# A change to a kernel

A Trainium2 kernel in raw Bass. Each change is traced through the code before it is run; then its result is given, and at the end why.

## The inputs

From the reference program:

~~~python
D_MODEL = 1024
BATCH = 1
SEQ = 1024
DEPTH = 1
GRID_W = 64
CTX_LEN = 256
N_MIXERS = 4
D_MIX = D_MODEL
D_GROUP = D_MIX // N_MIXERS
CHUNK = 64
SHORT_CONV = 3
N_DIR = 2
EPS = 1e-6
N_MOD = 6
GLA_HEADS = 4
GLA_DK = D_GROUP // (2 * GLA_HEADS)
GLA_DV = D_GROUP // GLA_HEADS
GLA_RANK = 16
GLA_TAU = 16.0
HY_ORDER = 2
HY_EMB = 33
HY_BANDS = (HY_EMB - 1) // 2
HY_FILTER_HIDDEN = 64
HY_DECAY_TARGET = 1e-2
HY_FAST_DECAY = 0.3
HY_SLOW_DECAY = 1.5
MB_HEADS = 4
MB_HEADDIM = D_GROUP // MB_HEADS
MB_STATE = 128
MB_GROUPS = 2
MB_CONV_CH = D_GROUP + 2 * MB_GROUPS * MB_STATE
DN_HEADS = 4
DN_DK = D_GROUP // DN_HEADS
DN_DV = D_GROUP // DN_HEADS
N_EXPERTS = 16
EC_CAPACITY = 2
D_EXPERT = 1024
GLA_COLS = 2 * GLA_HEADS * GLA_DK + 2 * D_GROUP + N_DIR * GLA_RANK
HY_COLS = (HY_ORDER + 1) * D_GROUP
MB_COLS = D_GROUP + MB_CONV_CH + N_DIR * MB_HEADS
DN_COLS = 4 * D_GROUP + 2 * N_DIR * DN_HEADS
D_IN_PROJ = GLA_COLS + HY_COLS + MB_COLS + DN_COLS
F32 = jnp.float32
~~~

The reference program's inputs, by name, type and shape:

~~~text
x: float32 [1, 1024, 1024]
c: float32 [1, 1024]
ctx: float32 [1, 256, 1024]
c_ctx: float32 [1024]
w_mod: float32 [1, 1024, 6144]
b_mod: float32 [1, 6144]
norm_g: float32 [1, 4, 1024]
w_in: float32 [1, 1024, 3640]
w_out: float32 [1, 1024, 1024]
gla_w2: float32 [1, 2, 16, 128]
gla_b: float32 [1, 2, 128]
gla_norm: float32 [1, 256]
hy_conv_w: float32 [1, 3, 768]
hy_conv_b: float32 [1, 768]
hy_w1: float32 [1, 33, 64]
hy_b1: float32 [1, 64]
hy_w2: float32 [1, 64, 64]
hy_b2: float32 [1, 64]
hy_w3: float32 [1, 64, 64]
hy_b3: float32 [1, 64]
hy_w4: float32 [1, 64, 1024]
hy_freq: float32 [1, 3, 64]
hy_d: float32 [1, 2, 256]
mb_conv_w: float32 [1, 3, 768]
mb_conv_b: float32 [1, 768]
mb_a_log: float32 [1, 2, 4]
mb_dt_bias: float32 [1, 2, 4]
mb_d: float32 [1, 4]
mb_norm: float32 [1, 256]
dn_conv_w: float32 [1, 3, 768]
dn_a_log: float32 [1, 2, 4]
dn_dt_bias: float32 [1, 2, 4]
dn_norm: float32 [1, 256]
moe_router: float32 [1, 1024, 16]
moe_w_gate: float32 [1, 16, 1024, 1024]
moe_w_up: float32 [1, 16, 1024, 1024]
moe_w_down: float32 [1, 16, 1024, 1024]
~~~

## The kernel

This version passes the check below. Parts that the changes do not touch are left out, as marked.

~~~python
import math
from collections import namedtuple
from contextlib import contextmanager
import numpy as np
import concourse.bass as bass
from concourse import mybir
F32 = mybir.dt.float32
F32R = mybir.dt.float32r
U32 = mybir.dt.uint32
ACT = mybir.ActivationFunctionType
ALU = mybir.AluOpType
AX = mybir.AxisListType
P = 128
D = 1024
KD = D // P
SEQ, CTX = 1024, 256
TOK = SEQ + CTX
CT, LT = CTX // P, SEQ // P
# ... lines 19 to 32 left out
NE = 16
# ... lines 34 to 36 left out
BANK = 512
# ... lines 38 to 45 left out
    low = (j <= c).astype(f)
# ... lines 47 to 64 left out
        offs, at = {}, 0
# ... lines 66 to 71 left out
BASE = SEQ // CLASSES
BT = BASE // P
def class_tokens(t):
    return CLASSES * P * (t % BT) + t // BT
BY_CLASS = np.concatenate([np.arange(r, SEQ, CLASSES) for r in range(CLASSES)])
# ... lines 77 to 79 left out
    half = np.stack([np.cos(th * (n + 0.5)), np.sin(th * (n + 0.5))]).astype(np.float32)[:, BY_CLASS]
    m = 4 * np.arange(BASE, dtype=np.float64)[:, None]
    taps = np.stack([np.stack([f(th * (m + at)) for at in (0, 2)]) for f in (np.cos, np.sin)]).astype(np.float32)
    turn = np.stack([np.cos(th[0]), np.sin(th[0]), -np.sin(th[0])]).astype(np.float32).reshape(3, BT, P)
# ... lines 84 to 95 left out
    (tab, _), (gla_tab, _) = tables()
    half, half_t, taps, turn = dft_tables()
# ... lines 98 to 100 left out
    def __init__(self, nc, at, end=SBUF_END):
        self.nc, self.at, self.end = nc, at, end
    def take(self, name, shape, dtype=F32):
        n = int(np.prod(shape[1:])) * 4
        t = self.nc.alloc_sbuf_tensor_at(name, list(shape), dtype, offset=self.at)
        self.at += (n + 31) // 32 * 32
        assert self.at <= self.end, (name, self.at, self.end)
        return t
# ... lines 109 to 137 left out
STAGES = []
@contextmanager
def Stage(nc, name, sems):
# ... lines 141 to 144 left out
    if not STAGES:
        STAGES.append(nc.alloc_semaphore("stage_ended"))
# ... lines 147 to 149 left out
        n, _, ring = n.partition("*")
# ... lines 151 to 153 left out
    block = Programs(nc, STAGES[0], 5 * (len(STAGES) - 1))
# ... lines 155 to 158 left out
def keep_busy(nc, S, bank, count):
    for _ in range(count):
        nc.tensor.matmul(S.ps[:, bank, 0:256], S.t("ident"), S.tab[:, 0:256], start=True, stop=True)
XB, PIECE_K = 10, 2
# ... lines 163 to 169 left out
        xt = [(plan if b >= 6 else over).take(f"x_tile{b}", [P, D]) for b in range(XB)]
        low = Plan(nc, S.yT_at, S.hT_at)
# ... lines 172 to 174 left out
        ss = low.take("x_sum", [P, T, 3])
# ... lines 176 to 320 left out
            def turn(t):
                pe.wait_ge(s.xs_done, t + 1)
                if t >= 2:
                    pe.wait_ge(s.evac_a, t - 1)
                    pe.wait_ge(s.evac_v, t - 1)
                for k in range(KD):
                    last = nc.tensor.transpose(S.ps[:, 6 * (t % 2) + k // 4, (k % 4) * P:(k % 4 + 1) * P],
                                               xn[t % 2][:, k::KD], S.t("ident"))
                last.then_inc(s.tr, 1)
# ... lines 330 to 352 left out
                    nc.tensor.transpose(S.ps[:, 7, 0:72], prow[:, :], S.t("ident")[0:72, 0:72]).then_inc(s.pcols_t, 1)
# ... lines 354 to 393 left out
def project_conv(nc, S, A, name, blocks, plan, norm, side, ctx=True, weights=None, later=False, part=None, ring=None, w=None, w_low=None,
                 act_at=None):
# ... lines 396 to 411 left out
        turned = {i: sum(len(groups[j]) for j in toks if j < i) + sum(n for j, n in side.extra.items() if j <= i)
                  for i in toks}
        side.first = {j: turned[j - 1] + len(groups[j - 1]) for j in side.extra}
        side.base = base
        @s.block.sync
        def _(sp):
            side.load(s, sp)
# ... lines 419 to 421 left out
        def _(pool):
            for b in range(2):
                last = nc.gpsimd.memset(line[b][:, 0:1], 0.0)
                last = nc.gpsimd.memset(line[b][:, 257:259], 0.0)
                last = nc.gpsimd.memset(line[b][:, 1283:1284], 0.0)
            last.then_inc(s.zeroed, 1)
# ... lines 428 to 673 left out
    def __init__(self, nc, S, o, gate, weight, gate_first, out, sq, stat, colmajor, banks, extra=None,
                 ready=False):
        self.ready = ready
        self.nc, self.S, self.o, self.gate, self.gate_first, self.out = nc, S, o, gate, gate_first, out
        self.w = weight
        self.sq, self.st, self.colmajor, self.banks, self.extra = sq, stat, colmajor, banks, extra
        self.held = {bank: g + 1 for g, bank in enumerate(banks)}
    def act(self, s, act):
        nc, st = self.nc, self.st
# ... lines 683 to 687 left out
        S = self.S
# ... lines 689 to 700 left out
        nc, o, sq, st, gate = self.nc, self.o, self.sq, self.st, self.gate
# ... lines 702 to 724 left out
        S = self.S
# ... lines 726 to 757 left out
    high = lambda k, x: h_high[k].rearrange("p a b -> p (a b)")[:, x.start - CTX:x.stop - CTX]
# ... lines 759 to 768 left out
        low = Plan(nc, S.yT_at, S.hT_at)
# ... lines 770 to 809 left out
        def _(pool):
            nc.gpsimd.memset(lr[32:33, :], 1.0).then_inc(s.ones, 1)
            pool.wait_ge(s.ones, 1)
            nc.gpsimd.memset(w2[:, :, :], 0.0).then_inc(s.w2, 1)
            pool.wait_ge(s.w_hi, 1)
            nc.gpsimd.tensor_tensor(S.w_low[:, :, 0:P], S.w[:, :, 0:P], cm_hi[0][:, :, :].bitcast(F32), ALU.subtract
                                    ).then_inc(s.w_lo_p, 1)
            for k in range(4, KD):
                pool.wait_ge(s.full_v, KD + k + 1)
                low_half(nc.gpsimd, k, HALVES[1]).then_inc(s.lo_p, 1)
# ... lines 820 to 1057 left out
            ch(nc.vector.tensor_scalar(mrow[:, 0, :], mrow[:, 0, :], S.t("ident")[0:4, 1:2], None, ALU.add))
            nc.vector.tensor_tensor(mrow[:, 0, :], mrow[:, 0, :], mrow[:, 1, :], ALU.mult).then_inc(s.rows_done, 1)
    plan.at = mark
    with Stage(nc, "gla_s", "cum exps prep_v prep_p attn masked o kv s_use s_ch o_out cleared split moved chain") as s:
        ex = [plan.take(f"gla_exp{b}", [P, 258]) for b in range(3)]
# ... lines 1063 to 1071 left out
        low = Plan(nc, S.yT_at, S.yT_at + 2 * SEQ * 4)
# ... lines 1073 to 1077 left out
        def _(sp):
            for k in range(1, 5):
                sp.dma_start(S.mb_high[k].bitcast(F32), h_high[k].bitcast(F32)).then_inc(s.moved, 16)
            load_weights(sp, S, A, MB0, MB_COLS - 8)
            sp.wait_ge(s.moved, 16 * 4)
# ... lines 1083 to 1202 left out
            def take(m):
                _, st, d, t = U[m]
                dve.wait_ge(s.o, m + 1 - NX)
                add_output(nc, dve, s, S.ps[:, 4 + m % 2, 0:DG], o, st, d, t, s.o_out)
# ... lines 1207 to 1218 left out
    first = st < T - st + 1
# ... lines 1220 to 1236 left out
        self.nc, self.S, self.dt, self.ga, self.cu, self.eu = nc, S, dt, ga, cu, eu
# ... lines 1238 to 1262 left out
        nc, ab = self.nc, self.abs
# ... lines 1264 to 1296 left out
    xt = plan.take("mb_x", [P, T, DG])
# ... lines 1298 to 1313 left out
    blocks = []
# ... lines 1315 to 1317 left out
        blocks.append(dict(col=256 + b * P, tap=24 + b, step=6, bias=42 + b, silu=True, colmajor=True, cm=cm, tok=tok,
                           latents=b >= 4))
    for b in range(2):
        blocks.append(dict(col=b * P, plain=True, colmajor=True, cm=None, tok=z[:, :, b * P:(b + 1) * P], latents=True))
    project_conv(nc, S, A, "mb_c", blocks, Plan(nc, small, small + 4 * 5152), norm, gates, part=S.mb_high, ring=ring,
                 w=S.w, w_low=S.w_low, act_at=S.stage_at + 3 * T * DG * 4)
    plan.at = mark
# ... lines 1325 to 1479 left out
    S.mb_y = nc.alloc_sbuf_tensor_at("mb_y", [P, 2, SEQ], F32, offset=S.stage_at + T * DG * 4)
# ... lines 1481 to 1488 left out
def deltanet(nc, S, A, norm):
# ... lines 1490 to 1506 left out
    blocks = []
    for b in range(6):
        tok = (qt, kt, vt)[b // 2][:, :, (b % 2) * P:(b % 2 + 1) * P]
        blocks.append(dict(col=b * P, tap=48 + b, step=6, bias=None, silu=True, colmajor=False, cm=None, tok=tok,
                           latents=b < 2))
# ... lines 1512 to 1515 left out
    low = Plan(nc, S.w_at, S.stage_at)
# ... lines 1517 to 1539 left out
        _, st, d, _ = U[n]
# ... lines 1541 to 1550 left out
        _, st, d, _ = U[n]
        at = st // 4 * P * 1024 + blocks_at(st, d) * 1024
# ... lines 1553 to 1564 left out
        at = st // 4 * P * 1024 + blocks_at(st, d) * 1024
# ... lines 1566 to 1583 left out
    def substitute(ops, ch, first=0, end=DB - 1):
# ... lines 1585 to 1605 left out
            def store(n):
                b = n % DN_RING
                sp.wait_ge(s.mt, n + 1)
                if n < NX:
                    sp.dma_start(A["dn_ma"][n, :, 0:512], MA[b][:, 0, :, :].rearrange("p h c -> p (h c)")
                                 ).then_inc(ma_st[b], 16)
                    return
                sp.wait_ge(s.at, lat(n))
                sp.dma_start(A["dn_ma"][n], MA[b][:, :, :, :].rearrange("p a h c -> p (a h c)")).then_inc(ma_st[b], 16)
            def blocks(n):
                sp.wait_ge(s.mt, n + 1)
                store_blocks(sp, n, MA[n % DN_RING], ma_st[n % DN_RING])
# ... lines 1618 to 1657 left out
                    last = nc.tensor.transpose(S.ps[:, 6, p * P:(p + 1) * P], Kb[n % 2][:, p * P:(p + 1) * P], S.t("ident"))
# ... lines 1659 to 1757 left out
            def turned(n):
                dve.wait_ge(s.kbt, n + 1)
                nc.vector.tensor_copy(KbT[n % 2][:, :, :].rearrange("p a c -> p (a c)"), S.ps[:, 6, 0:DG]).then_inc(s.kbc, 1)
# ... lines 1761 to 1802 left out
    with Stage(nc, "dn_s", "p5 p_sb pd tb dt rhs y yc z zc dz x tr wt ws vn qo ke kv s_new av o_out zero taken sub d_st chain "
# ... lines 1804 to 1852 left out
        def _(pool):
            pc = Chain(pool, s.pchain)
            for g in (1, 2):
                if g > 1:
                    pool.wait_ge(s.d_st, 16 * (g - 1))
                pc(clear(nc.gpsimd, pc))
                pool.wait_ge(g_in, gathered(g))
                take_blocks(nc.gpsimd).then_inc(s.taken, 1)
                pool.wait_ge(s.taken, g)
                substitute(nc.gpsimd, pc).then_inc(s.sub, 1)
        @s.block.tensor
        def _(pe):
            def p5(st, d):
# ... lines 1866 to 1873 left out
                D = (B1, B2)[d][i]
# ... lines 1875 to 1878 left out
            def pd(st, d):
# ... lines 1880 to 1884 left out
                D = (B2, B1)[d][i]
# ... lines 1886 to 2047 left out
        def _(dve):
# ... lines 2049 to 2053 left out
            def turned(st, d):
                n, t, b, i = unit(st, d)
                dve.wait_ge(bd_in[i], 64 * (st // 2 + 1))
                nc.vector.transpose(flat(B2[i]), flat(B1[i])).then_inc(s.tb, 1)
# ... lines 2058 to 2134 left out
    S.norm_end, S.hy_w = og_end, hy_w
# ... lines 2136 to 2138 left out
def gate_product(nc, S, out, t):
    c0, half = (CT + t) * P, slice(t % 2 * P, t % 2 * P + P)
    for k in range(KD):
        high, low = S.dn_high[k][:, t // 2, half], S.h_low[:, k, c0:c0 + P]
        nc.tensor.matmul(out, high, S.dn_wg_high[:, k, :], start=(k == 0), stop=False)
        nc.tensor.matmul(out, low, S.dn_wg_high[:, k, :], start=False, stop=False)
        last = nc.tensor.matmul(out, high, S.dn_wg_low[:, k, :], start=False, stop=(k == KD - 1))
    return last
class DeltaGates(Side):
# ... lines 2148 to 2150 left out
        self.nc, self.S, self.A, self.qt, self.kt, self.qT, self.kT = nc, S, A, qt, kt, qT, kT
# ... lines 2152 to 2155 left out
        self.ss = small.take("dn_norms", [P, 3, T + LT, HEADS])
# ... lines 2157 to 2170 left out
    def start_act(self, s, act):
        nc, ab = self.nc, self.abs
# ... lines 2173 to 2191 left out
    def unit_rows(self, ch, x, at, n, done):
        nc, ss = self.nc, self.ss
# ... lines 2194 to 2197 left out
    def k_squares(self, s, dve, ch, b):
        nc, half = self.nc, self.kt[:, :, b * P:(b + 1) * P]
# ... lines 2200 to 2202 left out
    def dve(self, s, dve, ch, i):
        nc, eu, be, ss = self.nc, self.eu, self.be, self.ss
# ... lines 2205 to 2232 left out
    def act(self, s, act, i):
        nc, ss = self.nc, self.ss
# ... lines 2235 to 2246 left out
    def pe(self, s, pe, i):
        nc, S, ident = self.nc, self.S, self.S.t("ident")
# ... lines 2249 to 2300 left out
class FilterLayers(Side):
# ... lines 2302 to 2305 left out
        self.nc, self.A, self.at = nc, A, plan.at
# ... lines 2307 to 2316 left out
        self.end = plan.at
# ... lines 2318 to 2344 left out
    def taps(self, n):
        bank = 6 - 2 * (n % 2)
        for q in range(2):
            r, lt = self.rows(q), self.order[n]
# ... lines 2349 to 2385 left out
def hyena(nc, S, A, norm):
    plan = Plan(nc, S.stage_at)
    v = plan.take("hy_v", [P, LT, DG])
    x1 = plan.take("hy_x1", [P, LT, DG])
    mark = plan.at
    blocks = []
# ... lines 2392 to 2394 left out
        blocks.append(dict(col=b * P, tap=b, step=6, bias=18 + b, silu=False, colmajor=False, cm=cm, tok=tok,
                           by_class=True))
    side = FilterLayers(nc, A, Plan(nc, S.norm_end))
    side.ps = S.ps
# ... lines 2399 to 2402 left out
    side.order = ORDER_T
# ... lines 2404 to 2407 left out
    low = Plan(nc, S.hT_at, S.stage_at)
    taps = low.take("hy_taps", [P, LT, 2, 2, DG])
    fwd = low.take("hy_fwd", [P, 2, LT, BASE])
# ... lines 2411 to 2414 left out
    high = plan.at
# ... lines 2416 to 2425 left out
    fwd_in, y_back = nc.alloc_semaphore("hy_fwd_in"), nc.alloc_semaphore("hy_y_back")
    w_out_in = nc.alloc_semaphore("out_w_in")
    S.w_out = Plan(nc, S.hT_at + KD * D * 4, S.stage_at).take("w_out", [P, KD, D])
# ... lines 2429 to 2431 left out
    with Stage(nc, "hy_f", "tables turn_in d_in centre conv_1 conv_2 x2 taps tapped first skipped mixed even odd copied turned added_even "
# ... lines 2433 to 2441 left out
        turn = plan.take("hy_turn", [P, 3, BT])
# ... lines 2443 to 2457 left out
        def _(pe):
# ... lines 2459 to 2465 left out
            def even(b):
# ... lines 2467 to 2558 left out
        def _(act):
            last = blocks[-1]
            at = last["tap"] + last["step"]
            nc.scalar.activation(conv[:, LAT_AT:1283], line[:, LAT_AT:1283], ACT.Identity,
                                 bias=S.pcols[:, last["bias"]:last["bias"] + 1], scale=S.pcols[:, at:at + 1]).then_inc(s.centre, 1)
# ... lines 2564 to 2566 left out
            for b in range(BT):
# ... lines 2568 to 2576 left out
                for j, w in enumerate((2, 2, 1, 1)):
                    last = nc.scalar.activation(tu[:, j, :], S.ps[:, 4 + j, :], ACT.Copy, scale=turn[:, w, b:b + 1])
                last.then_inc(s.turned, 1)
# ... lines 2580 to 2596 stand in the diff
        p2 = plan.take("hy_p2", [P, CLASSES, 2, P])
        ab = plan.take("hy_ab", [P, 2, 2, P])
        cd = plan.take("hy_cd", [P, 2, 2, P])
        ev = plan.take("hy_odd", [P, 2, 2, P])
# ... lines 2601 to 2607 stand in the diff
                sp.dma_start(inv[:, q, :, :], A["dft_inv"][q].rearrange("(t p) k -> p t k", p=P)).then_inc(s.tab, 16)
            sp.wait_ge(s.fwd, 4 * BT - 2)
            load_out(sp, 0)
            sp.wait_ge(w_out_in, 32)
            sp.wait_ge(y_back, 16 * len(KEPT))
        @s.block.tensor
        def _(pe):
# ... lines 2615 to 2623 left out
            def inverse(u):
# ... lines 2625 to 2632 left out
                for r in range(CLASSES):
                    bank, at = 4 + r // 2, (r % 2) * 256
                    first, end = b == 0 and r % 2 == 0, b == BT - 1 and r % 2 == 1
                    if o == 0:
                        for h in range(2):
                            nt = BT * r + h
                            for q in range(2):
                                last = nc.tensor.matmul(S.ps[:, bank, at + h * P:at + h * P + P],
                                                        inv[:, q, b, nt * P:(nt + 1) * P], W[:, g, b, r, q, :],
                                                        start=first and h == q == 0, stop=end and h == q == 1)
                    else:
                        for q in range(2):
                            last = nc.tensor.matmul(S.ps[:, bank, at:at + BASE], W[:, g, b, r, q, :],
                                                    inv[:, q, b, r * BASE:(r + 1) * BASE],
# ... lines 2647 to 2683 stand in the diff
            def put(j):
                act.wait_ge(s.part, j + 1)
                nc.scalar.activation(S.part[j][:, :], S.ps[:, 6:8, :].rearrange("p a b -> p (a b)"), ACT.Copy).then_inc(s.put, 1)
            for u, o, g, b in UNITS:
                if u >= 2:
                    act.wait_ge(s.odd_half, u - 1)
                if u:
# ... lines 2691 to 2716 stand in the diff
                u, o, g, b = UNITS[u]
                dve.wait_ge(s.even, u + 1)
                if u >= 2:
                    dve.wait_ge(s.fwd, u - 1)
# ... lines 2721 to 2774 left out
    SPENT.extend([fwd_in, win_in, y_back, w_out_in] + S.hy_w)
HALF_AT = 32
KEPT = (0, 1, 4, 5)
PART = (1, 3, 5, 7)
def project_out(nc, S, A):
# ... lines 2780 to 2796 stand in the diff
    rc = low.take("row_cols", [P, 2, KD])
    rs = low.take("router_scaled", [P, 2, KD, NE])
# ... lines 2799 to 2804 stand in the diff
        def tile_cols(x, t):
            return x[:, :, t * P:(t + 1) * P]
        @s.block.sync
        def _(sp):
            sp.dma_start(rt[:, :, :], A["moe_router"][0].rearrange("(k p) n -> p k n", p=P)).then_inc(s.r_in, 16)
            for j in range(2):
                sp.dma_start(rr[KD * j:KD * j + KD, :], A["rows"][1 + j, :].rearrange("(k p) -> k p", p=P)).then_inc(s.rr_in, 16)
# ... lines 2812 to 2816 left out
            for t in range(LT + 1):
# ... lines 2818 to 2821 left out
                if t >= 1:
# ... lines 2823 to 2825 left out
                    if u < ADDED:
                        sp.wait_ge(s.x1d, u + 1)
                        sp.dma_start(A["out"][0, u * P:(u + 1) * P, :], x1[:, u, :]).then_inc(S.x_out, 16)
            for b in range(2):
                sp.wait_ge(s.h2s[b], 16 * LT // 2)
# ... lines 2831 to 2851 stand in the diff
                pe.wait_ge(s.ht_v, t)
            for k in range(KD):
                if k == 0 and t == LT - 1:
                    pe.wait_ge(s.x1h, 1)
                elif k == 0 or k == KD // 2 and t == LT - 1:
                    pe.wait_ge(s.x1d, t + 1)
                last = nc.tensor.transpose(S.ps[:, 4 + k // 4, (k % 4) * P:(k % 4 + 1) * P],
                                           x1[:, t, k * P:(k + 1) * P], S.t("ident"))
                if k % 4 == 3:
                    last.then_inc(s.tr, 1)
        def router(pe, t):
            if t >= 1:
                pe.wait_ge(s.lgd, t)
            else:
                pe.wait_ge(s.shifted, 1)
            for k in range(KD):
                if k % 4 == 0:
                    pe.wait_ge((s.ht_a, s.ht_v)[k // 4], t + 1)
                last = nc.tensor.matmul(S.ps[:, 6, 0:NE], hT[:, k, :], rs[:, 0, k, :], start=(k == 0), stop=(k == KD - 1))
            last.then_inc(s.lg, 1)
        def turned(pe, t):
            pe.wait_ge(s.af, t + 1)
            if t >= 1:
# ... lines 2875 to 2896 stand in the diff
            pe.wait_ge(s.rs, 2)
# ... lines 2898 to 2927 stand in the diff
            nc.scalar.activation(st[:, t, 1:2], st[:, t, 0:1], ACT.Sqrt, bias=S.eps[:, 0:1], scale=1.0 / D
                                 ).then_inc(s.rt, 1)
        def square_x(act, t):
            act.wait_ge(s.x1d, t + 1)
            nc.scalar.activation(S.junk[:, :], x1[:, t, :], ACT.Square, accum_out=st[:, t, 3:4]).then_inc(s.ss2, 1)
            act.wait_ge(s.ss2, t + 1)
            nc.scalar.activation(st[:, t, 4:5], st[:, t, 3:4], ACT.Sqrt, bias=S.eps[:, 0:1], scale=1.0 / D
                                 ).then_inc(s.rt2, 1)
# ... lines 2936 to 2969 stand in the diff
            for x in sm:
                ch(nc.vector.memset(x[:, NE:HALF_AT], 0.0))
# ... lines 2972 to 2980 stand in the diff
            dve.wait_ge(s.r_in, 16)
            for j in range(2):
                nc.vector.tensor_tensor(rs[:, j, :, :], rt[:, :, :], rc[:, j, :].unsqueeze(2).to_broadcast([P, KD, NE]), ALU.mult
                                        ).then_inc(s.rs, 1)
            dve.wait_ge(s.rows_in, 48)
            def logits(u):
                dve.wait_ge(s.lg, u + 1)
                nc.vector.scalar_tensor_tensor(lt[u % 2][:, :], S.ps[:, 6, 0:NE], st[:, u, 2:3], cb[:, :], ALU.mult, ALU.add
                                               ).then_inc(s.lgd, 1)
                dve.wait_ge(s.lgd, u + 1)
                nc.vector.tensor_reduce(st[:, u, 6:7], lt[u % 2][:, :], AX.X, ALU.max, negate=True).then_inc(s.mx, 1)
            def affinity(u):
                dve.wait_ge(s.ex, u + 1)
                ch(nc.vector.reciprocal(st[:, u, 5:6], st[:, u, 7:8]))
                nc.vector.tensor_scalar(sm[u % 2][:, 0:NE], sm[u % 2][:, 0:NE], st[:, u, 5:6], None, ALU.mult
                                        ).then_inc(s.af, 1)
            def turn(u):
                dve.wait_ge(s.tr, 2 * u + 2)
                nc.vector.tensor_copy(hT[:, 4:8, :], S.ps[:, 5, :].rearrange("p (k c) -> p k c", c=P)
                                      ).then_inc(s.ht_v, 1)
            def store(u):
                dve.wait_ge(s.at, u + 1)
                h, c = HALF_AT * (u // 4), u % 4 * P
                nc.vector.tensor_copy(affT[h:h + HALF_AT, c:c + P], S.ps[h:h + HALF_AT, 7, 0:P]).then_inc(s.at_o, 1)
            def normed(t):
                dve.wait_ge(s.rt2, t + 1)
                ch(nc.vector.reciprocal(st[:, t, 2:3], st[:, t, 4:5]))
                if t >= 2:
                    dve.wait_ge(s.h2s[t % 2], 16 * (t // 2))
# ... lines 3010 to 3038 stand in the diff
                    c = slice(h * 512, h * 512 + 512)
                    nc.vector.scalar_tensor_tensor(tm[t % 2][:, c], S.ps[:, 2 * (t % 2) + h, :], st[:, t, 2:3], rows[:, 0, c],
                                                   ALU.mult, ALU.mult).then_inc(s.y_sc, 1)
# ... lines 3042 to 3059 stand in the diff
def piece_at(q):
    if q < 8:
# ... lines 3062 to 3071 left out
def experts(nc, S, A):
    N = NE * PIECES
    plan = Plan(nc, S.moe_at, S.raw_at)
    wh = [plan.take(f"w_hi{i}", [P, 2048], F32R) for i in range(RING)]
    wl = [plan.take(f"w_lo{i}", [P, 2048], F32R) for i in range(RING)]
# ... lines 3077 to 3085 left out
    high = Plan(nc, S.raw_at + EARLY * 8192, S.x1_at)
# ... lines 3087 to 3094 left out
    cut = early.take("top_join", [P, 4, NE])
    last = Plan(nc, S.moe_at)
    S.m = [last.take(f"moe_rows{t}", [P, D]) for t in range(LT)]
    S.g = last.take("gate_row", [P, D])
    S.m_in = [nc.alloc_semaphore(f"fin_m_in{t}") for t in range(LT)]
    S.g_in = nc.alloc_semaphore("fin_g_in")
    S.fin_at = last.at
    flat = lambda x: x[:, :, :].rearrange("p k c -> p (k c)")
    two = lambda b: S.ps[:, b:b + 2, :].rearrange("p a b -> p (a b)")
    with Stage(nc, "moe", "chain picked turned cols hi lo used xtr xh_done xl_done sg hid atr ah al y half") as s:
        @s.block.sync
        def _(sp):
            for q in range(N):
                if q >= RAW:
                    sp.wait_ge(s.lo, q - RAW + 1)
                load_piece(sp, S, A, q)
            sp.wait_ge(S.y_added, NE * 16 + 16)
            for t in range(LT):
                sp.dma_start(S.m[t][:, :], A["moe_sum"][t * P:(t + 1) * P, :]).then_inc(S.m_in[t], 16)
                if t == 0:
                    sp.dma_start(S.g[:, :], A["rows"][3, :].partition_broadcast(P)).then_inc(S.g_in, 16)
# ... lines 3116 to 3143 left out
                last = nc.tensor.transpose(S.ps[:, k // 4, (k % 4) * P:(k % 4 + 1) * P], xs[:, k::KD], S.t("ident"))
# ... lines 3145 to 3149 left out
                last = nc.tensor.transpose(S.ps[:, k // 4, (k % 4) * P:(k % 4 + 1) * P], a[:, k::KD], S.t("ident"))
            last.then_inc(s.atr, 1)
        def product(pe, q, h, l, bank, halves=(0, 1), done=s.used):
# ... lines 3153 to 3162 left out
        def _(pe):
            pe.wait_ge(s.picked, 1)
            first = slice(0, NE)
            for b, (x, half) in enumerate(((val, first), (back, second), (idf, first), (idf, second))):
                last = nc.tensor.transpose(S.ps[:, b, 0:NE], x[half, :], S.t("ident")[half, half])
# ... lines 3168 to 3324 left out
    st = plan.take("moe_stats", [P, LT, 3])
    with Stage(nc, "fin", "ss rt chain sc out st st_sum") as s:
        @s.block.sync
        def _(sp):
            for t in range(ADDED, LT - 1):
                sp.wait_ge(s.out, t + 1 - ADDED)
                sp.dma_start(A["out"][0, t * P:(t + 1) * P, :], m[t][:, :]).then_inc(s.st, 16)
            for h in range(2):
                sp.wait_ge(s.out, LT - ADDED + h)
                c = slice(h * 512, h * 512 + 512)
                sp.dma_start(A["out"][0, (LT - 1) * P:, c], m[LT - 1][:, c]).then_inc(s.st, 16)
            sp.wait_ge(s.st, 16 * (LT - ADDED) + 16)
        @s.block.gpsimd
        def _(pool):
            pool.wait_ge(S.x_out, 16 * ADDED)
            for t in range(ADDED):
                pool.wait_ge(s.sc, t + 1)
                pool.dma_start(A["out"][0, t * P:(t + 1) * P, :], m[t][:, :], accum_op=ALU.add).then_inc(s.st_sum, 16)
            pool.wait_ge(s.st_sum, 16 * ADDED)
        @s.block.scalar
        def _(act):
            for t in range(LT):
                act.wait_ge(S.m_in[t], 16)
                if t:
                    act.wait_ge(s.ss, t)
                nc.scalar.activation(sq[:, :], m[t][:, :], ACT.Square, accum_out=st[:, t, 0:1]).then_inc(s.ss, 1)
                act.wait_ge(s.ss, t + 1)
                nc.scalar.activation(st[:, t, 1:2], st[:, t, 0:1], ACT.Sqrt, bias=S.eps[:, 0:1], scale=1.0 / D
                                     ).then_inc(s.rt, 1)
# ... lines 3354 to 3375 left out
def program(nc, A):
    S = Store()
    SPENT.clear()
    STAGES.clear()
    (tab, S.off), (gla_tab, S.goff) = tables()
    S.gn = gla_tab.shape[1]
    plan = Plan(nc, SBUF0)
    S.tab = plan.take("tables", [P, tab.shape[1]])
    S.spare_at = plan.at
    plan.at += 8192
    S.pcols = plan.take("param_cols", [P, 69])
    S.norm_cols = plan.take("norm_cols", [P, 3, 2])
# ... lines 3388 to 3436 left out
    def t(name):
        o, n = S.off[name]
        return S.tab[:, o:o + n]
    S.t = t
    with nc.psum_tensor("ps", [P, 8, BANK], F32) as ps, nc.semaphore("w_ready") as w_ready, nc.semaphore("w_first") as w_first, \
            nc.semaphore("xs_in") as xs_in, nc.semaphore("y_added") as y_added, nc.semaphore("x_out") as x_out, \
            nc.semaphore("raw_in0") as raw_in0, nc.semaphore("raw_in1") as raw_in1, \
            nc.semaphore("raw_in2") as raw_in2, nc.semaphore("raw_in3") as raw_in3, \
            nc.semaphore("raw_in4") as raw_in4, nc.semaphore("raw_in5") as raw_in5:
# ... lines 3446 to 3450 left out
            def _(dve):
                nc.vector.memset(S.eps[:, :], EPS)
                nc.vector.memset(S.eps64[:, :], EPS * HV)
                nc.vector.memset(S.one[:, :], 1.0)
                nc.vector.memset(S.zero[:, :], 0.0)
                nc.vector.memset(S.ones[:, :], 1.0)
# ... lines 3457 to 3466 left out
            def _(sp):
                sp.wait_ge(S.w_ready, S.w_count)
# ... lines 3469 to 3476 left out
def declare(nc, arrays):
    A = {n: nc.dram_tensor("in_" + n, a.shape, F32, kind="ExternalInput").ap() for n, a in arrays.items()}
    A["rows"] = nc.dram_tensor("rows", (4, D), F32, kind="Internal").ap()
# ... lines 3480 to 3496 left out
~~~

## The check

Each version is built for the chip and then run in the instruction-level simulator with its race detector on. The run must end, and the outputs must be finite and agree with the reference within bounds. A version can fail by a data race, a semaphore race, a deadlock, NaN or inf, wrong values, a read of memory that it has not written, or a refusal by the build. The simulator fills memory that was never written with NaN and refuses most reads of bytes that still belong to an earlier tile.

## Change 1, to the kernel above

~~~diff
--- before.py
+++ after.py
@@ -2580,17 +2580,10 @@
     low = Plan(nc, S.hT_at, S.stage_at)
     inv = low.take("hy_inv", [P, 2, BT, SEQ])
     assert low.at <= S.hT_at + KD * D * 4
-    S.w_out_low = nc.alloc_sbuf_tensor_at("w_out_lo", [P, KD, D], F32R, offset=S.hT_at + KD * D * 4)
-    S.y_low = nc.alloc_sbuf_tensor_at("yT_lo", [P, KD, SEQ], F32R, offset=S.yT_at)
-    S.w_out_rest = nc.alloc_sbuf_tensor_at("w_out_hi_rest", [P, 4, D], F32R, offset=low.at)
-    assert low.at + 4 * D * 4 == S.hT_at + KD * D * 4
-    wo, wl, wh, yl = S.w_out, S.w_out_low, S.w_out_rest, S.y_low
-    yh = [nc.alloc_sbuf_tensor_at(f"yT_hi_part{j}", [P, 4, P], F32R, offset=S.stage_at - (4 - j) * 2048)
-          for j in range(len(PART))]
     S.part = [nc.alloc_sbuf_tensor_at(f"y_part{j}", [P, D], F32, offset=at)
               for j, at in enumerate((SBUF_END - 8288, SBUF_END - 4192, S.spare_at, S.spare_at + 4096))]
     plan = Plan(nc, high)
-    with Stage(nc, "hy_d", "tab fwd even odd_half ab x p yc pq w inv z fin w_hi w_lo y_hi y_lo part put") as s:
+    with Stage(nc, "hy_d", "tab fwd even odd_half ab x p yc pq w inv z fin part put") as s:
         W = plan.take("hy_w", [P, 2, BT, CLASSES, 2, P])
         X = plan.take("hy_x", [P, CLASSES, 2, P])
         p1 = plan.take("hy_p1", [P, CLASSES, 2, P])
@@ -2601,7 +2594,6 @@
         X8 = X[:, :, :, :].rearrange("p s q c -> p (s q) c")
         assert plan.at <= SBUF_END - 8288
         UNITS = [(u, u // (2 * BT), u // BT % 2, u % BT) for u in range(4 * BT)]
-        tile_of = lambda x, t: x[:, 4:8, t * P:(t + 1) * P]
         @s.block.sync
         def _(sp):
             for q in range(2):
@@ -2647,37 +2639,38 @@
                                                     start=first and q == 0, stop=end and q == 1)
                     if end:
                         last.then_inc(s.inv, 1)
-            def part(j):
-                pe.wait_ge(s.w_lo, 4)
-                pe.wait_ge(s.y_lo, j + 1)
-                if j:
+            def part(j, first, end):
+                if j and first == 4:
                     pe.wait_ge(s.put, j)
-                y_low = tile_of(yl, PART[j])
-                for k in range(4):
+                for k in range(first, end):
                     for h in range(2):
-                        out, c = S.ps[:, 6 + h, :], slice(h * 512, h * 512 + 512)
-                        nc.tensor.matmul(out, yh[j][:, k, :], wh[:, k, c], start=(k == 0), stop=False)
-                        nc.tensor.matmul(out, yh[j][:, k, :], wl[:, 4 + k, c], start=False, stop=False)
-                        last = nc.tensor.matmul(out, y_low[:, k, :], wh[:, k, c], start=False, stop=(k == 3))
-                last.then_inc(s.part, 1)
+                        last = nc.tensor.matmul(S.ps[:, 6 + h, :], S.yT[:, k, PART[j] * P:PART[j] * P + P],
+                                                S.w_out[:, k, h * 512:h * 512 + 512], start=(k == 4), stop=(k == 7))
+                if end == 8:
+                    last.then_inc(s.part, 1)
+            pe.wait_ge(w_out_in, 16)
+            pe.wait_ge(y_back, 16 * len(KEPT))
+            part(0, 4, 5)
             spectrum(2)
+            part(0, 5, 8)
             spectrum(3)
             pe.wait_ge(s.tab, 32)
             inverse(0)
+            part(1, 4, 5)
             inverse(1)
-            part(0)
+            part(1, 5, 8)
             inverse(2)
             spectrum(4)
             spectrum(5)
             inverse(3)
-            part(1)
+            part(2, 4, 8)
             inverse(4)
             spectrum(6)
             spectrum(7)
             inverse(5)
-            part(2)
+            part(3, 4, 6)
             inverse(6)
-            part(3)
+            part(3, 6, 8)
             inverse(7)
         @s.block.scalar
         def _(act):
@@ -2691,26 +2684,13 @@
                     act.wait_ge(s.ab, u)
                 nc.scalar.activation(ev[:, :, :, :].rearrange("p r q c -> p (r q c)"), S.ps[:, 2 * (u % 2) + 1, :], ACT.Copy
                                      ).then_inc(s.even, 1)
-                if u == 0:
-                    act.wait_ge(w_out_in, 16)
-                    for k in range(4):
-                        nc.scalar.activation(wh[:, k, :], wo[:, 4 + k, :], ACT.Copy).then_inc(s.w_hi, 1)
-                if u == 1:
-                    act.wait_ge(y_back, 16 * len(KEPT))
-                    for j, t in enumerate(PART):
-                        nc.scalar.activation(yh[j][:, :, :], tile_of(S.yT, t), ACT.Copy).then_inc(s.y_hi, 1)
-                if u in (3, 5):
-                    put(u // 2 - 1)
-            put(2)
+                if u == 2:
+                    put(0)
+                if u == 3:
+                    put(1)
+                if u == 5:
+                    put(2)
             put(3)
-        @s.block.gpsimd
-        def _(pool):
-            for k in range(4):
-                pool.wait_ge(s.w_hi, k + 1)
-                nc.gpsimd.tensor_tensor(wl[:, 4 + k, :], wo[:, 4 + k, :], wh[:, k, :], ALU.subtract).then_inc(s.w_lo, 1)
-            for j, t in enumerate(PART):
-                pool.wait_ge(s.y_hi, j + 1)
-                nc.gpsimd.tensor_tensor(tile_of(yl, t), tile_of(S.yT, t), yh[j][:, :, :], ALU.subtract).then_inc(s.y_lo, 1)
         @s.block.vector
         def _(dve):
             def unit(u):
@@ -2780,17 +2760,17 @@
     wo = S.w_out
     low = Plan(nc, S.hT_at, S.hT_at + KD * D * 4)
     rows = low.take("row_broadcasts", [P, 3, D])
-    yh = [low.take("yT_hi0", [P, KD, P], F32R)]
-    yl, wl = S.y_low, S.w_out_low
+    xt = [low.take(f"res_x{b}", [P, D]) for b in range(2)]
+    tm = [low.take(f"res_tmp{b}", [P, D]) for b in range(2)]
+    y_high = [low.take("yT_hi0", [P, KD, P], F32R)]
+    yl = nc.alloc_sbuf_tensor_at("yT_lo", [P, KD, SEQ], F32R, offset=S.yT_at)
+    wl = nc.alloc_sbuf_tensor_at("w_out_lo", [P, KD, D], F32R, offset=S.hT_at + KD * D * 4)
     low = Plan(nc, S.hT_at + 2 * KD * D * 4)
     h2 = [low.take(f"h2_{b}", [P, D]) for b in range(2)]
     hT = low.take("h2T", [P, KD, P])
     st = low.take("out_stats", [P, LT, 8])
-    w_first = low.take("w_out_hi_first", [P, 4, D], F32R)
-    wh = [w_first[:, k, :] for k in range(4)] + [S.w_out_rest[:, k, :] for k in range(4)]
-    xt = [low.take(f"res_x{b}", [P, D]) for b in range(2)]
-    tm = [low.take(f"res_tmp{b}", [P, D]) for b in range(2)]
-    yh.append(low.take("yT_hi1", [P, KD, P], F32R))
+    wh = low.take("w_out_hi", [P, KD, D], F32R)
+    y_high.append(low.take("yT_hi1", [P, KD, P], F32R))
     rt = low.take("router", [P, KD, NE])
     sm = [low.take(f"aff{b}", [P, HALF_AT]) for b in range(2)]
     rr = low.take("row_blocks", [2 * KD, P])
@@ -2799,6 +2779,10 @@
     cb = low.take("router_shift", [P, NE])
     lt = [low.take(f"logits{b}", [P, NE]) for b in range(2)]
     x1, affT = S.x1, S.affT
+    half = [nc.alloc_sbuf_tensor_at(f"yT_hi_half{j}", [P, 4, P], F32R, offset=at)
+            for j, at in enumerate((S.x1_at + 6 * D * 4, S.x1_at + 6 * D * 4 + 2048, low.at))]
+    assert low.at + 2048 <= S.x1_at - 8192
+    yh = [half[(0, 1, 0, 2)[PART.index(t)]] if t in PART else y_high[t // 2 % 2] for t in range(LT)]
     with Stage(nc, "out", "rows_in r_in x_in*2 y ss rt y_sc x1d ss2 rt2 h2m h2d h2s*2 tr ht_a ht_v lg mx ex af at at_o "
                           "chain zero zst yh yl wh wl rr_in rr_t rc rs shift shifted x1h lgd h2l joined") as s:
         cut = lambda t: slice(0, 4 if t in PART else KD)
@@ -2831,21 +2815,26 @@
             sp.wait_ge(s.zst, 16 * LT)
         @s.block.gpsimd
         def _(pool):
-            for t in range(LT):
-                if t + 1 < LT:
-                    pool.wait_ge(s.yl, t + 1)
-                    pool.wait_ge(s.yh, t + 2)
-                    k = cut(t + 1)
-                    nc.gpsimd.tensor_tensor(tile_cols(yl, t + 1)[:, k, :], tile_cols(S.yT, t + 1)[:, k, :],
-                                            yh[(t + 1) % 2][:, k, :], ALU.subtract).then_inc(s.yl, 1)
-                if t == LT - 1:
-                    break
-                pool.wait_ge(s.y_sc, t + 1)
-                pool.wait_ge(s.x_in[t % 2], 16 * (t // 2 + 1))
-                nc.gpsimd.tensor_tensor(x1[:, t, :], tm[t % 2][:, :], xt[t % 2][:, :], ALU.add).then_inc(s.x1d, 1)
+            def lower(t):
+                pool.wait_ge(s.yl, t)
+                pool.wait_ge(s.yh, t + 1)
+                k = cut(t)
+                nc.gpsimd.tensor_tensor(tile_cols(yl, t)[:, k, :], tile_cols(S.yT, t)[:, k, :], yh[t][:, k, :],
+                                        ALU.subtract).then_inc(s.yl, 1)
+            def shifted(t):
                 pool.wait_ge(s.rows_in, 48)
                 pool.wait_ge(s.h2m, t + 1)
                 nc.gpsimd.tensor_tensor(h2[t % 2][:, :], h2[t % 2][:, :], rows[:, 2, :], ALU.add).then_inc(s.h2d, 1)
+            lower(1)
+            for t in range(LT):
+                if t + 2 < LT:
+                    lower(t + 2)
+                if t < LT - 1:
+                    pool.wait_ge(s.y_sc, t + 1)
+                    pool.wait_ge(s.x_in[t % 2], 16 * (t // 2 + 1))
+                    nc.gpsimd.tensor_tensor(x1[:, t, :], tm[t % 2][:, :], xt[t % 2][:, :], ALU.add).then_inc(s.x1d, 1)
+                if t >= 1:
+                    shifted(t - 1)
         def turn_rows(pe, t):
             if t >= 1:
                 pe.wait_ge(s.ht_a, t)
@@ -2875,22 +2864,21 @@
                 pe.wait_ge(s.at_o, t)
             h = HALF_AT * (t // 4)
             nc.tensor.matmul(S.ps[h:h + HALF_AT, 7, 0:P], sm[t % 2][:, :], S.t("ident"), start=True, stop=True).then_inc(s.at, 1)
-        def order(t):
-            return (0, 1, 2, 3) if t in PART else (4, 5, 6, 7, 0, 1, 2, 3)
+        def blocks(t):
+            return range(4 if t in PART else KD)
         def product(t, h, k):
             out, c = S.ps[:, 2 * (t % 2) + h, :], slice(h * 512, (h + 1) * 512)
-            nc.tensor.matmul(out, yh[t % 2][:, k, :], wh[k][:, c], start=(k == order(t)[0]), stop=False)
-            nc.tensor.matmul(out, yh[t % 2][:, k, :], wl[:, k, c], start=False, stop=False)
-            return nc.tensor.matmul(out, yl[:, k, t * P:(t + 1) * P], wh[k][:, c], start=False, stop=(k == order(t)[-1]))
+            nc.tensor.matmul(out, yh[t][:, k, :], wh[:, k, c], start=(k == 0), stop=False)
+            nc.tensor.matmul(out, yh[t][:, k, :], wl[:, k, c], start=False, stop=False)
+            return nc.tensor.matmul(out, yl[:, k, t * P:(t + 1) * P], wh[:, k, c], start=False, stop=(k == blocks(t)[-1]))
         @s.block.tensor
         def _(pe):
             pe.wait_ge(s.rr_in, 32)
             nc.tensor.transpose(S.ps[:, 7, 0:2 * KD], rr[:, :], S.t("ident")[0:2 * KD, 0:2 * KD]).then_inc(s.rr_t, 1)
             keep_busy(nc, S, 6, 4)
             pe.wait_ge(s.yl, 1)
-            for k in order(0):
-                if k < 4:
-                    pe.wait_ge(s.wl, k + 1)
+            for k in range(KD):
+                pe.wait_ge(s.wl, k + 1)
                 for h in range(2):
                     last = product(0, h, k)
             last.then_inc(s.y, 1)
@@ -2898,30 +2886,35 @@
             for k in range(KD):
                 last = nc.tensor.matmul(S.ps[:, 6, 0:NE], S.ones[:, :], rs[:, 1, k, :], start=(k == 0), stop=(k == KD - 1))
             last.then_inc(s.shift, 1)
-            for t in range(1, LT + 3):
-                if t < LT:
-                    pe.wait_ge(s.yl, t + 1)
-                    if t >= 2:
-                        pe.wait_ge(s.y_sc, t - 1)
-                for h in range(2):
-                    if h == 1 and 2 <= t <= LT + 1:
-                        router(pe, t - 2)
-                    if t < LT:
-                        for k in order(t):
-                            last = product(t, h, k)
-                if t < LT:
-                    last.then_inc(s.y, 1)
-                if 1 <= t <= LT:
-                    turn_rows(pe, t - 1)
+            for t in range(1, LT):
+                pe.wait_ge(s.yl, t + 1)
+                if t >= 2:
+                    pe.wait_ge(s.y_sc, t - 1)
+                for k in blocks(t):
+                    product(t, 0, k)
+                if t >= 2:
+                    turn_rows(pe, t - 2)
+                for k in blocks(t):
+                    last = product(t, 1, k)
+                last.then_inc(s.y, 1)
+                if t >= 2:
+                    router(pe, t - 2)
                 if t >= 3:
                     turned(pe, t - 3)
+            for t in (LT - 2, LT - 1):
+                turn_rows(pe, t)
+                router(pe, t)
+            for t in (LT - 3, LT - 2, LT - 1):
+                turned(pe, t)
         def square_y(act, t):
             if t in PART:
                 act.wait_ge(s.joined, PART.index(t) + 1)
             else:
                 act.wait_ge(s.y, t + 1)
+            if t >= 2:
+                act.wait_ge(s.ss2, t - 1)
             if t >= 1:
-                act.wait_ge(s.ss2, t)
+                act.wait_ge(s.ss, t)
             y = S.ps[:, 2 * (t % 2):2 * (t % 2) + 2, :].rearrange("p a b -> p (a b)")
             nc.scalar.activation(S.junk[:, :], y, ACT.Square, accum_out=st[:, t, 0:1]).then_inc(s.ss, 1)
             act.wait_ge(s.ss, t + 1)
@@ -2936,34 +2929,39 @@
         @s.block.scalar
         def _(act):
             nc.scalar.activation(yh[0][:, :, :], tile_cols(S.yT, 0), ACT.Copy).then_inc(s.yh, 1)
-            for k in range(4):
-                nc.scalar.activation(wh[k], wo[:, k, :], ACT.Copy).then_inc(s.wh, 1)
-            for t in range(LT + 2):
-                if t + 1 < LT:
-                    if t >= 1:
-                        act.wait_ge(s.y, t)
-                    k = cut(t + 1)
-                    nc.scalar.activation(yh[(t + 1) % 2][:, k, :], tile_cols(S.yT, t + 1)[:, k, :], ACT.Copy).then_inc(s.yh, 1)
-                if t == LT:
-                    square_x(act, LT - 1)
-                    act.wait_ge(s.tr, 2 * t - 1)
-                    nc.scalar.activation(hT[:, 0:4, :], S.ps[:, 4, :].rearrange("p (k c) -> p k c", c=P), ACT.Copy
-                                         ).then_inc(s.ht_a, 1)
+            for k in range(KD):
+                nc.scalar.activation(wh[:, k, :], wo[:, k, :], ACT.Copy).then_inc(s.wh, 1)
+            def high(t):
+                k = cut(t)
+                if t >= 4:
+                    act.wait_ge(s.y, t - 3)
+                nc.scalar.activation(yh[t][:, k, :], tile_cols(S.yT, t)[:, k, :], ACT.Copy).then_inc(s.yh, 1)
+            def exponential(u):
+                act.wait_ge(s.mx, u + 1)
+                nc.scalar.activation(sm[u % 2][:, 0:NE], lt[u % 2][:, :], ACT.Exp, bias=st[:, u, 6:7],
+                                     accum_out=st[:, u, 7:8]).then_inc(s.ex, 1)
+            def turn_left(u):
+                act.wait_ge(s.tr, 2 * u + 1)
+                nc.scalar.activation(hT[:, 0:4, :], S.ps[:, 4, :].rearrange("p (k c) -> p k c", c=P), ACT.Copy
+                                     ).then_inc(s.ht_a, 1)
+            high(1)
+            for t in range(LT):
+                if t + 2 < LT:
+                    high(t + 2)
+                if t >= 1:
+                    square_x(act, t - 1)
+                if t >= 3:
+                    exponential(t - 3)
                 if t >= 2:
-                    u = t - 2
-                    act.wait_ge(s.mx, u + 1)
-                    nc.scalar.activation(sm[u % 2][:, 0:NE], lt[u % 2][:, :], ACT.Exp, bias=st[:, u, 6:7],
-                                         accum_out=st[:, u, 7:8]).then_inc(s.ex, 1)
+                    turn_left(t - 2)
                 if t == LT - 1:
                     nc.scalar.activation(st[:, t, 7:8], S.eps[:, 0:1], ACT.Sqrt)
-                    square_y(act, t)
-                if 1 <= t < LT:
-                    act.wait_ge(s.tr, 2 * t - 1)
-                    nc.scalar.activation(hT[:, 0:4, :], S.ps[:, 4, :].rearrange("p (k c) -> p k c", c=P), ACT.Copy
-                                         ).then_inc(s.ht_a, 1)
-                if t < LT - 1:
-                    square_y(act, t)
-                    square_x(act, t)
+                square_y(act, t)
+            turn_left(LT - 2)
+            square_x(act, LT - 1)
+            turn_left(LT - 1)
+            for u in (LT - 3, LT - 2, LT - 1):
+                exponential(u)
         @s.block.vector
         def _(dve):
             ch = Chain(dve, s.chain)
@@ -2972,9 +2970,9 @@
             nc.vector.memset(S.zrow[:, :], 0.0).then_inc(s.zero, 1)
             dve.wait_ge(s.yh, 1)
             nc.vector.tensor_tensor(tile_cols(yl, 0), tile_cols(S.yT, 0), yh[0][:, :, :], ALU.subtract).then_inc(s.yl, 1)
-            for k in range(4):
+            for k in range(KD):
                 dve.wait_ge(s.wh, k + 1)
-                nc.vector.tensor_tensor(wl[:, k, :], wo[:, k, :], wh[k], ALU.subtract).then_inc(s.wl, 1)
+                nc.vector.tensor_tensor(wl[:, k, :], wo[:, k, :], wh[:, k, :], ALU.subtract).then_inc(s.wl, 1)
             dve.wait_ge(s.rr_t, 1)
             nc.vector.tensor_copy(rc[:, :, :].rearrange("p j k -> p (j k)"), S.ps[:, 7, 0:2 * KD]).then_inc(s.rc, 1)
             dve.wait_ge(s.rc, 1)
@@ -3010,29 +3008,29 @@
                 nc.vector.scalar_tensor_tensor(h2[t % 2][:, :], x1[:, t, :], st[:, t, 2:3], rows[:, 1, :],
                                                ALU.mult, ALU.mult).then_inc(s.h2m, 1)
             for t in range(LT):
+                y = S.ps[:, 2 * (t % 2):2 * (t % 2) + 2, :].rearrange("p a b -> p (a b)")
+                if t >= 1:
+                    normed(t - 1)
+                if t >= 3:
+                    logits(t - 3)
+                    affinity(t - 3)
                 if t >= 2:
-                    logits(t - 2)
-                    affinity(t - 2)
+                    turn(t - 2)
                 if t in PART:
                     dve.wait_ge(s.y, t + 1)
-                    y = S.ps[:, 2 * (t % 2):2 * (t % 2) + 2, :].rearrange("p a b -> p (a b)")
                     nc.vector.tensor_tensor(y, y, S.part[PART.index(t)][:, :], ALU.add).then_inc(s.joined, 1)
-                if t >= 1:
-                    turn(t - 1)
                 dve.wait_ge(s.rt, t + 1)
                 ch(nc.vector.reciprocal(st[:, t, 2:3], st[:, t, 1:2]))
                 if t >= 2:
                     dve.wait_ge(s.x1d, t - 1)
-                y = S.ps[:, 2 * (t % 2):2 * (t % 2) + 2, :].rearrange("p a b -> p (a b)")
                 if t < LT - 1:
                     nc.vector.scalar_tensor_tensor(tm[t % 2][:, :], y, st[:, t, 2:3], rows[:, 0, :], ALU.mult, ALU.mult
                                                    ).then_inc(s.y_sc, 1)
                     if t == 0:
                         dve.wait_ge(s.shift, 1)
                         nc.vector.tensor_copy(cb[:, :], S.ps[:, 6, 0:NE]).then_inc(s.shifted, 1)
-                    normed(t)
-                    if t >= 3:
-                        store(t - 3)
+                    if t >= 4:
+                        store(t - 4)
                     continue
                 dve.wait_ge(s.x_in[t % 2], 16 * (t // 2 + 1))
                 for h in range(2):
@@ -3042,18 +3040,22 @@
                     dve.wait_ge(s.y_sc, LT + h)
                     nc.vector.tensor_tensor(x1[:, t, c], tm[t % 2][:, c], xt[t % 2][:, c], ALU.add
                                             ).then_inc((s.x1h, s.x1d)[h], 1)
-            store(LT - 4)
+            turn(LT - 2)
+            store(LT - 5)
+            logits(LT - 3)
             logits(LT - 2)
             turn(LT - 1)
             dve.wait_ge(s.x1h, 1)
             dve.wait_ge(s.x1d, LT)
             normed(LT - 1)
-            store(LT - 3)
+            affinity(LT - 3)
+            logits(LT - 1)
             affinity(LT - 2)
+            affinity(LT - 1)
+            store(LT - 4)
             dve.wait_ge(s.h2m, LT)
             nc.vector.tensor_tensor(h2[(LT - 1) % 2][:, :], h2[(LT - 1) % 2][:, :], rows[:, 2, :], ALU.add).then_inc(s.h2l, 1)
-            logits(LT - 1)
-            affinity(LT - 1)
+            store(LT - 3)
             store(LT - 2)
             store(LT - 1)
 PIECES, RAW, RING, EARLY = 12, 6, 4, 4
~~~

### Trace

Step 1. Hunks in order.
- hy_d setup: drops the split halves of w_out and yT and the semaphores w_hi, w_lo, y_hi, y_lo.
- hy_d PE: `part(j, first, end)` does plain fp32 products from `S.yT` and `S.w_out`, k 4..7, into banks 6 and 7, interleaved with spectrum and inverse.
- hy_d ACT and Pool: `put` moves to u = 2, 3, 5 and the end; the Pool block goes.
- out layout: `xt`, `tm` and `y_high[0]` lie at hT_at; `wh` is 8 blocks; `half` lies in x1 tile 6 and at low.at.
- out Pool: `lower` runs two tiles ahead, `shifted` one behind.
- out PE: `turn_rows(t-2)`, `router(t-2)`, `turned(t-3)`, then a tail.
- out ACT and DVE: one tile more of lag, stores at t-4, a new tail.

Step 2. hy_d inputs. PE takes over the removed ACT waits: `pe.wait_ge(w_out_in, 16)` and `pe.wait_ge(y_back, 16 * len(KEPT))`. `load_out(sp, 0)` is issued only after fwd reaches 6, and SP then wants w_out_in at 32, so 16 stands for the earlier load, the same count the old ACT code took for blocks 4..7. hy_d's SP issues no y_back transfer; those are issued in left-out lines. Blocks 4..7 are what is read.

Step 3. Do the split groups in banks 6 and 7 survive? `start=(k == 4)`, `stop=(k == 7)`, one group per bank. The printed inverse writes banks 4 + r // 2, that is 4 and 5; the printed even copy reads banks 1 and 3. The full spectrum lines are left out. part(1) begins behind `s.put` >= 1, so put(0) has read the banks.

Step 4. Does put block ACT in a cycle? put(0) follows even(2) and needs part(0), issued right after spectrum(2). put(1) follows even(3) and needs part(1), after inverse(1); the next ACT work, even(4), needs spectrum(4), later still on PE. put(2) follows even(5); part(2) follows inverse(3), behind spectrum(5). part(3) wants put >= 3, and put(2) gives it. No cycle appears in the printed lines.

Step 5. Layout at hT_at: rows 12288 + xt 8192 + tm 8192 + y_high[0] 4096 = 32768 = KD * D * 4, an exact fit. In the second plan the old 16384 + 8192 + 8192 becomes 32768 for `wh`, so low.at does not move. The 2048 more for half[2] is under an assert whose x1_at is not printed; the total cannot be formed.

Step 6. yh reuse. Even tiles use y_high[t // 2 % 2]: 0, 1, 0, 1. Odd tiles use half 0, 1, 0, 2. Every reuse is four tiles apart, and `act.wait_ge(s.y, t - 3)` asks for product(t-4): high(5) needs y >= 2, so product(1) has read half 0. x1 tile 6 is written by Pool after y_sc >= 7, which follows y = 7, after product(5) in PE order; matmuls complete in program order.

Step 7. In-place low halves. DVE runs `wl[:, k, :]` behind wh >= k + 1 for eight k, and PE waits wl >= k + 1. lower(t) waits yl >= t and yh >= t + 1. Each high half exists before its source is overwritten.

Step 8. `S.junk`: square_x(t-1) precedes square_y(t), yet square_y waits only ss2 >= t - 1. Is the last writer uncovered? square_x(t-1) itself ends its square with `act.wait_ge(s.ss2, t + 1)` for its own index, so ss2 is already at t. Covered.

Step 9. The store chain, steady state. `turned(t)` waits af >= t + 1 and, for t >= 1, `pe.wait_ge(s.at_o, t)`. PE iteration 6 runs turn_rows(4), router(4), turned(3), needing at_o >= 3. DVE at t = 6 does normed(5), logits(3), affinity(3), turn(4), tile 6's scaling, then store(2). turn(4) needs tr >= 10, met by turn_rows(4); rt >= 7 needs y = 7, incremented before router(4). store(2) needs at >= 3, from turned(2) in iteration 5. at_o becomes 3 and turned(3) goes.

Step 10. Last loop trip, t = 7. PE: block products with turn_rows(5) between them (tr = 12), y = 8, router(5), turned(4). turned(4) needs af >= 5 and at_o >= 4. af: DVE at t = 7 runs affinity(4), so it reaches 5. at_o: the store in the loop stands under `if t < LT - 1:` and `if t >= 4: store(t - 4)`, giving store(0), (1), (2) at t = 4, 5, 6. Trip 7 takes the other path and stores nothing. at_o is 3.

Step 11. Where is store(3)? After the DVE loop: `turn(LT - 2)`, then `store(LT - 5)`. turn(6) waits `s.tr` >= 2 * 6 + 2 = 14. tr rises by 2 per turn_rows (k = 3 and 7), and rows 0..5 gave 12. turn_rows(6) stands in `for t in (LT - 2, LT - 1)`, after the PE loop and therefore after turned(4). PE waits at_o = 4 from DVE; DVE waits tr = 14 from PE. No other printed line increments either semaphore. ACT goes on to `turn_left(6)`, waiting tr >= 13, and cannot help. This is a closed cycle on every schedule.

Step 12. The tail, were it reached: `sm[1]`. exponential(7) waits only mx >= 8, from logits(7) after router(7), while turned(5) is issued after router(7) and waits at_o >= 5, that is store(4), which DVE issues after affinity(7). So turned(5) would transpose tile 7's affinities in place of tile 5's. That would be a wrong-value fault, but it lies behind the cycle.

Step 13. Weighing. hy_d and the buffer reuse hold in the printed lines; the unprinted x1_at leaves the assert open. The cycle in the out stage is certain once reached: PE in turned(4), DVE in turn(6). It comes before the `sm[1]` overwrite. The forecast is a deadlock.

Verdict before the run: it deadlocks (chance of passing: 2 in 100).

### Result

The version deadlocked.

~~~text
DeadlockException: Deadlock detected!
simulate(): machine quiescent with 28 timeline(s) still parked — deadlock:
  core 0 I-10428: parked on SemWait { wait: SyncWait { sync_type: semaphore, id: 180, ant_name: Some("out_at_o0"), wait_mode: sem_ge_imm, wait_value: Some(4), wait_reg: None }, receive_overhead_ns: 29 }
  core 0 I-10600: parked on SemWait { wait: SyncWait { sync_type: semaphore, id: 172, ant_name: Some("out_tr0"), wait_mode: sem_ge_imm, wait_value: Some(13), wait_reg: None }, receive_overhead_ns: 8 }
  core 0 I-10789: parked on SemWait { wait: SyncWait { sync_type: semaphore, id: 172, ant_name: Some("out_tr0"), wait_mode: sem_ge_imm, wait_value: Some(14), wait_reg: None }, receive_overhead_ns: 7 }
[cut]
~~~

## Trying a fix

Steps 10 and 11 found it: I-10428 is PE's turned(4) at out_at_o0 >= 4, I-10789 DVE's turn(6) at out_tr0 >= 14, I-10600 ACT's turn_left(6) at 13. store(3) must precede turn(6); step 12's sm[1] overwrite is mended too.

~~~diff
--- before.py
+++ after.py
@@ -2904,6 +2904,8 @@
             for t in (LT - 2, LT - 1):
                 turn_rows(pe, t)
+                if t == LT - 1:
+                    turned(pe, LT - 3)
                 router(pe, t)
-            for t in (LT - 3, LT - 2, LT - 1):
+            for t in (LT - 2, LT - 1):
                 turned(pe, t)
         def square_y(act, t):
@@ -3041,6 +3043,6 @@
                     nc.vector.tensor_tensor(x1[:, t, c], tm[t % 2][:, c], xt[t % 2][:, c], ALU.add
                                             ).then_inc((s.x1h, s.x1d)[h], 1)
+            store(LT - 5)
             turn(LT - 2)
-            store(LT - 5)
             logits(LT - 3)
             logits(LT - 2)
@@ -3050,8 +3052,8 @@
             normed(LT - 1)
             affinity(LT - 3)
+            store(LT - 4)
             logits(LT - 1)
             affinity(LT - 2)
             affinity(LT - 1)
-            store(LT - 4)
             dve.wait_ge(s.h2m, LT)
             nc.vector.tensor_tensor(h2[(LT - 1) % 2][:, :], h2[(LT - 1) % 2][:, :], rows[:, 2, :], ALU.add).then_inc(s.h2l, 1)
~~~

store(3) needs only at >= 4, from turned(3) in PE trip 6, so turned(4) is released. turned(5) now follows turn_rows(7), which lets ACT reach exponential(5), and DVE runs affinity(5) and store(4) before logits(7). Thus router(7), and with it exponential(7), comes after the read of sm[1]. No space or count changes. The risk is a race or wrong value in the tail, which has not yet run. Chance of passing: 86 in 100.

The patched version passed the check.

The run confirms that the build accepts the patched version and that it ends with agreeing values in the simulator; it was not run on a chip. The patch cures the cycle and keeps the change's longer lag. The try's "store(3) must precede turn(6)" is too strict: by the printed waits, issuing turn_rows(6) before turned(4) on PE would open the cycle too, since DVE's turn(6) would then pass and store(3) would follow. No run tried that. It gives up some overlap in the tail: router(7) now waits behind turned(5), and so behind affinity(5) and store(4). No run tested that `sm[1]` part alone. The printed code shows no further place to mend.

## Why change 1 failed

Each engine program runs in order, so a wait holds back everything behind it. An acknowledgement that another engine awaits inside its loop must not stand behind a wait on that engine's tail. This follows from the code's order and waits. In the kernel before the change, `store(t - 3)` ran store(3) in trip 6, ahead of turned(4). A chip would hang too, by the code's waits; the Trainium skill's page "Debugging Trainium Hangs" lists unsatisfiable semaphore waits as a cause.

The trace in hindsight. The forecast of a deadlock was right, and steps 10 and 11 decided it. Step 12's second fault is real in the code, though no run reached it unpatched: nothing orders exponential(7)'s write to `sm[1]` after turned(5)'s read. The kernel before the change had that order, since PE issued turned(5) in trip 8 and router(7) in trip 9; the patched version restores it. Steps 2 to 4 rested partly on left-out hy_d lines; the first run, in reaching the out stage, settles that hy_d does not hang, and the patched version's pass settles its values. Step 5's open assert is settled as well, since the build produced a program.

To carry over. When a software-pipelined loop gets one more tile of lag, write out the last trip and the tail for every engine: check that each acknowledgement another engine awaits inside its loop is issued before this engine waits on that engine's tail, and that buffers indexed by `% 2` still cover the longer lag.
